# A change to a kernel

A Trainium2 kernel in Tile for eight cores. Each change is traced through the code before it is run; then its result is given, and at the end why.

## The inputs

From the reference program:

~~~python
D_MODEL = 1024
BATCH = 1
SEQ = 256
DEPTH = 2
GRID_W = 64
CTX_LEN = 256
EPS = 1e-6
GLA_HEADS = 4
GLA_DK = 64
GLA_DV = 128
GLA_GATE_RANK = 16
GLA_GATE_NORM = 16.0
GLA_CHUNK = 64
MLA_HEADS = 4
MLA_NOPE = 128
MLA_ROPE = 64
MLA_V = 128
MLA_Q_RANK = 256
MLA_KV_RANK = 128
MLA_SCALE = (MLA_NOPE + MLA_ROPE) ** -0.5
ROPE_BASE = 10000.0
Q_BLOCK = 128
GLA_QK_W = GLA_HEADS * GLA_DK
GLA_V_W = GLA_HEADS * GLA_DV
MLA_V_W = MLA_HEADS * MLA_V
D_MIX = GLA_V_W + MLA_V_W
IN_PARTS = (('gla_q', GLA_QK_W), ('gla_k', GLA_QK_W), ('gla_v', GLA_V_W),
            ('gla_gf', GLA_GATE_RANK), ('gla_gb', GLA_GATE_RANK), ('gla_r', GLA_V_W),
            ('mla_cq', MLA_Q_RANK), ('mla_ckv', MLA_KV_RANK), ('mla_kr', MLA_ROPE))
D_IN = sum(w for _, w in IN_PARTS)
ALL_PARTS = tuple(n for n, _ in IN_PARTS)
CTX_STATE_PARTS = ('gla_k', 'gla_v', 'gla_gf', 'gla_gb', 'mla_ckv', 'mla_kr')
D_FF_DENSE = 2816
N_EXPERTS = 8
TOP_K = 2
D_FF_EXPERT = 3584
N_MOE = DEPTH // 2
def setup_float32(seed: int = 0) -> dict:
    key = jax.random.key(0)
    ks = iter(jax.random.split(key, 32))
    nrm = lambda shape, scale: jax.random.normal(next(ks), shape, jnp.float32) * scale
    gain = lambda shape: 1.0 + 0.02 * jax.random.normal(next(ks), shape, jnp.float32)
    D = D_MODEL
    return {
        'x': nrm((BATCH, SEQ, D), 1.0),
        'c': nrm((BATCH, D), 1.0),
        'ctx': nrm((BATCH, CTX_LEN, D), 1.0),
        'c_ctx': nrm((D,), 1.0),
        'w_mod': nrm((DEPTH, D, 6 * D), 0.5 * D ** -0.5),
        'b_mod': nrm((DEPTH, 6 * D), 0.02),
        'ln1_g': gain((DEPTH, D)),
        'ln2_g': gain((DEPTH, D)),
        'w_in': nrm((DEPTH, D, D_IN), D ** -0.5),
        'w_gla_g2': nrm((DEPTH, 2, GLA_GATE_RANK, GLA_QK_W), GLA_GATE_RANK ** -0.5),
        'b_gla_g2': nrm((DEPTH, 2, GLA_QK_W), 0.1),
        'gla_norm_g': gain((DEPTH, GLA_DV)),
        'mla_q_norm_g': gain((DEPTH, MLA_Q_RANK)),
        'w_uq': nrm((DEPTH, MLA_Q_RANK, MLA_HEADS * (MLA_NOPE + MLA_ROPE)), MLA_Q_RANK ** -0.5),
        'mla_kv_norm_g': gain((DEPTH, MLA_KV_RANK)),
        'w_ukv': nrm((DEPTH, MLA_KV_RANK, MLA_HEADS * (MLA_NOPE + MLA_V)), MLA_KV_RANK ** -0.5),
        'w_out': nrm((DEPTH, D_MIX, D), D_MIX ** -0.5),
        'ffn_w_gate': nrm((N_DENSE, D, D_FF_DENSE), D ** -0.5),
        'ffn_w_up': nrm((N_DENSE, D, D_FF_DENSE), D ** -0.5),
        'ffn_w_down': nrm((N_DENSE, D_FF_DENSE, D), D_FF_DENSE ** -0.5),
        'router_w': nrm((N_MOE, D, N_EXPERTS), D ** -0.5),
        'exp_w_gate': nrm((N_MOE, N_EXPERTS, D, D_FF_EXPERT), D ** -0.5),
        'exp_w_up': nrm((N_MOE, N_EXPERTS, D, D_FF_EXPERT), D ** -0.5),
        'exp_w_down': nrm((N_MOE, N_EXPERTS, D_FF_EXPERT, D), D_FF_EXPERT ** -0.5),
        'final_norm_g': gain((D,)),
    }
def setup_float32(seed=0):
    import zlib
    import numpy as np
    out = dict(_drawn_inputs(seed))
    spreads = {}
    factors = {'ln1_g': 4.993,
     'ln2_g': 4.263,
     'b_gla_g2': 4.007,
     'gla_norm_g': 6.498,
     'mla_q_norm_g': 8.0,
     'mla_kv_norm_g': 8.0,
     'final_norm_g': 2.855}
    for name, (base, spread) in spreads.items():
        noise = np.random.default_rng([zlib.crc32(name.encode()), seed]).standard_normal(out[name].shape)
        drawn = base * np.exp(spread * noise) if base else spread * noise
        out[name] = jnp.asarray(drawn.astype(out[name].dtype))
    for name, factor in factors.items():
        out[name] = (out[name] * factor).astype(out[name].dtype)
    return out
def setup_inputs():
    return {k: jnp.asarray(v).astype(jnp.bfloat16) for k, v in setup_float32(0).items()}
~~~

## The kernel

This version passes the check below. Parts that the changes do not touch are left out, as marked.

~~~python
import ml_dtypes
import numpy as np
import concourse.bass as bass
from concourse import mybir
BF = mybir.dt.bfloat16
F16 = mybir.dt.float16
F32 = mybir.dt.float32
FR = mybir.dt.float32r
I32 = mybir.dt.int32
A = mybir.AluOpType
ACT = mybir.ActivationFunctionType
AX = mybir.AxisListType
SH8 = ("core_a", "core_b", "hbm")
SH4 = ("core_b", "hbm")
SHA = ("core_a", "core_b")
EPS = 1e-6
SCALE = 192.0 ** -0.5
KB = 1024
def input_shard_spec():
    return {
        "w_gla_g2": (None, None, None, SH4),
        "b_gla_g2": (None, None, SH4),
# ... lines 23 to 33 left out
N_FR = 10
N_CONST = 13
def const_tables():
    t = np.zeros((128, N_CONST * 128), np.float32)
    blk = lambda i: t[:, i * 128:(i + 1) * 128]
    r = np.arange(128)
    blk(C_I)[:] = np.eye(128)
# ... lines 41 to 51 left out
    for d in range(64):
        rot[d, d] = 1.0
        if d % 32 < 16:
            rot[d + 16, 64 + d] = -1.0
        else:
            rot[d - 16, 64 + d] = 1.0
    blk(C_U)[:] = (r[:, None] < r[None, :])
# ... lines 59 to 66 left out
    cs[64:128, :256] = np.concatenate([np.sin(ar), np.sin(ar), np.sin(ac), np.sin(ac)])
    return t, cs
def kernel(tc, ins, outs):
    nc = tc.nc
    V, S, T, GP, SP = nc.vector, nc.scalar, nc.tensor, nc.gpsimd, nc.sync
    G = [list(range(8))]
    SYNC = mybir.DependencyInfo(mybir.DependencyClass.Sync, mybir.DependencyReason.DATA)
# ... lines 74 to 76 left out
    with sp_cm as sp, ar_cm as ar, ps_cm as pp, tc.manual_schedule():
        def at(slot, shape, dt, name, off=0):
            return ar.tile(shape, dt, name=name, offset=slot * 8 * KB + off)
        def bank(dt=F32):
            return pp.tile([128, 512 if dt in (F32, FR) else 1024], dt, name="bank", tag="bank")
        def mm(out, lhsT, rhs, start, stop):
            return T.matmul(out, lhsT=lhsT, rhs=rhs, start=start, stop=stop)
        gate = [None]
        def dma(eng, out, in_):
            i = eng.dma_start(out=out, in_=in_)
            if gate[0] is not None:
                tc.add_manual_dep(i.ins, gate[0].ins.name, SYNC, reason="keep the DMA queue free for exchanges")
            return i
        rc0 = at(11, [128, 8, 2, 2], F32, "rc0", off=5504)
        rcm = at(11, [128, 8, 10, 2], F32, "rcm", off=5632)
# ... lines 92 to 96 left out
        tmr = sp.tile([128, 2, 1024], BF, name="tmr")
        tmc = sp.tile([128, 2, 16], BF, name="tmc")
        rc7 = [sp.tile([128, 8, 2, 32], F16, name=f"rc7_{i}") for i in range(4)]
        outall = sp.tile([128, 2, 1024], BF, name="outall")
        crow = sp.tile([16, 128], BF, name="crow")
# ... lines 102 to 112 left out
        identb = sp.tile([128, 128], BF, name="identb")
# ... lines 114 to 118 left out
        wg2b = sp.tile([128, 2, 128], BF, name="wg2b")
        GP.memset(wg2b[:], 0.0)
        vr1 = sp.tile([128, 128], BF, name="vr1")
        vr2 = sp.tile([18, 128], BF, name="vr2")
# ... lines 123 to 129 left out
        epsc = sp.tile([128, 1], F32, name="epsc")
        V.memset(epsc[:], EPS)
        junkw = sp.tile([128, 512], BF, name="junkw")
        V.memset(junkw[:], 0.0)
        def warm(n):
            ps = bank()
            for i in range(n):
                mm(ps[:], junkw[:, 0:128], junkw[:], i == 0, i == n - 1)
        psc = bank(BF)
        T.transpose(psc[:, 0:16], crow[:], identb[0:16, 0:16])
        cT = sp.tile([128, 16], F32, name="cT")
        V.tensor_copy(cT[:], psc[:, 0:16])
        csg = sp.tile([128, 16], F32, name="csg")
# ... lines 143 to 147 left out
        c4 = sp.tile([128, 8, 4], F16, name="c4")
        cTv = cT[:].rearrange("p (c k) -> p k c", c=2)
        V.tensor_copy(c4[:, :, 0:2], cTv)
        V.tensor_tensor(c4[:, :, 2:4], cTv, c4[:, :, 0:2], A.subtract)
        def mod_mm(psv, w, t0, t1):
            for t in range(t0, t1):
                for k in range(8):
                    mm(psv[:, t, :], w[:, k, t * 128:(t + 1) * 128], c4[:, k, :], k == 0, k == 7)
        def mod_sum(psv, ntile, o):
            sb = sp.tile([128, ntile, 2], F32, name=f"ms{ntile}")
            V.tensor_copy(sb[:], psv[:, :, 2:4])
            return V.tensor_tensor(o, psv[:, :, 0:2], sb[:], A.add)
        allrecv = [rc0[:], rcm[:], h2all[:], hall[:], tmr[:], tmc[:], outall[:]] + \
            [t[:] for t in rc1[0] + rc1[1] + rc3 + rc7]
        with tc.collective(replica_groups=G, shared_outs=allrecv, sems=26) as cc:
            semi = iter(cc.sems)
            def send(dst, src, **kw):
                s = next(semi)
                n = cc.remote_dma_broadcast_einops(dst, src, remote_sem=s, **kw)
                return dst, s, n
            def recv(h):
                dst, s, n = h
                cc.wait_inc(s, n, acquire=[dst])
            ss = sp.tile([128, 4], F32, name="ss")
            rs = sp.tile([128, 4], F32, name="rs")
            rsh = sp.tile([128, 4], F16, name="rsh")
            rsl = sp.tile([128, 4], F32, name="rsl")
            dg = actf[:].rearrange("p a c -> p (a c)")[:, 0:1024].rearrange("p (t h c) -> p t h c", t=4, h=2)
            def squares(c):
                a_, b_ = 2 * c, 2 * c + 1
                junk = at(19, [128, 1024], BF, f"junk{a_}")
                S.activation(junk[:], xt[:, a_, :], ACT.Square, accum_out=ss[:, a_:a_ + 1])
                junk = at(19, [128, 1024], BF, f"junk{b_}", off=2048)
                V.scalar_tensor_tensor(junk[:], xt[:, b_, :], 1.0, xt[:, b_, :], A.mult, A.mult,
                                       accum_out=ss[:, b_:b_ + 1])
            def rstds(c):
                s2 = slice(2 * c, 2 * c + 2)
                S.activation(rs[:, s2], ss[:, s2], ACT.Ln, scale=1.0 / 1024, bias=epsc[:])
                S.activation(rs[:, s2], rs[:, s2], ACT.Exp, scale=-0.5)
                V.tensor_copy(rsh[:, s2], rs[:, s2])
                V.tensor_tensor(rsl[:, s2], rs[:, s2], rsh[:, s2], A.subtract)
# ... lines 189 to 192 left out
            m0 = sp.tile([128, 2, 2], F32, name="m0")
# ... lines 194 to 206 left out
            def load_win(l, dst, sel):
                v = ins["w_in"][l].rearrange("(k p) c -> p k c", p=128)
                for i in sel:
                    dma(SP, dst[:, :, dst_[i]:dst_[i] + wid[i]], v[:, :, bass.ds(offs[i], wid[i])])
# ... lines 211 to 216 left out
            cbt = sp.tile([128, N_CONST * 128], BF, name="cbt")
# ... lines 218 to 224 left out
            cs = sp.tile([128, 512], F32, name="cs")
# ... lines 226 to 238 left out
            def load_ffn():
                dma(SP, wfg, ins["ffn_w_gate"][0].rearrange("(k p) c -> p k c", p=128))
                dma(SP, wfu, ins["ffn_w_up"][0].rearrange("(k p) c -> p k c", p=128))
                dma(SP, wfd[:, 0:2, :], ins["ffn_w_down"][0, 0:256].rearrange("(k p) c -> p k c", p=128))
                dma(SP, wfd[0:96, 2, :], ins["ffn_w_down"][0, 256:352])
# ... lines 244 to 263 left out
            done = [0]
            def load_pieces(cnt, g=None):
                gate[0] = g
                for n, off, kind, e, i, shape, src, sl in pieces[done[0]:done[0] + cnt]:
                    if (kind, e, i) not in etile:
                        etile[kind, e, i] = at(slots[n], shape, BF, f"e{kind}{e}{i}", off=off)
                    dma(SP, etile[kind, e, i][:, sl, :], src)
                done[0] += cnt
# ... lines 272 to 279 left out
            vT = sp.tile([128, 144], F32, name="vT")
            V.tensor_copy(vT[:], psv1[:, 0:144])
            vT1, vT2 = vT[:, 0:128], vT[:, 128:144]
            bc2 = lambda ap, n: ap.unsqueeze(2).to_broadcast([128, n, 2])
            rstds(1)
            for t in range(2, 4):
# ... lines 286 to 288 left out
            b1[0] = sp.tile([128, 8, 2], F32, name="b1_0")
            a1[0] = sp.tile([128, 8, 2], F32, name="a1_0")
            recv(hnd0)
            r0 = rc0[:].rearrange("p r t c -> p (r t) c")
            V.tensor_tensor(b1[0][:], r0[:, 0:8, :], bc2(vT1[:, 0:8], 8), A.add)
            tmpa = sp.tile([128, 8, 2], F32, name="tmpa")
            V.tensor_tensor(tmpa[:], r0[:, 8:16, :], bc2(vT1[:, 8:16], 8), A.add)
            V.scalar_tensor_tensor(a1[0][:], tmpa[:], 1.0, bc2(vT1[:, 96:104], 8), A.add, A.mult)
            cst = sp.tile([128, N_FR * 128], FR, name="cst")
            cb = lambda i, n=1: cst[:, i * 128:(i + n) * 128]
            cbf = lambda i, n=1: cbt[:, i * 128:(i + n) * 128]
            GP.tensor_copy(w0[:, :, 0:128], wi0[:, :, 0:128])
            GP.tensor_copy(w0[:, :, 384:448], wi0[:, :, 384:448])
            GP.tensor_copy(cst[:], cbt[:, 0:N_FR * 128])
            wg2r = sp.tile([128, 2, 128], FR, name="wg2r")
            GP.tensor_copy(wg2r[:], wg2b[:])
            GP.tensor_copy(w0[:, :, 128:256], wi0[:, :, 128:256])
            wkvr = sp.tile([128, 2, 256], FR, name="wkvr")
            wuqr = sp.tile([128, 2, 2, 128], FR, name="wuqr")
            wr2 = sp.tile([128, 2, 2, 128], FR, name="wr2")
            GP.tensor_copy(w0[:, :, 256:384], wi0[:, :, 256:384])
            def fold_kv(l):
                GP.tensor_scalar(wkvr[:, l, :], wukvb[:, l, :], vT2[:, 14 + l:15 + l], None, A.mult)
            def fold_q(l):
                for k in range(2):
                    g = vT2[:, 10 + 2 * l + k:11 + 2 * l + k]
                    GP.tensor_scalar(wuqr[:, l, k, :], wuqb[:, l, k, 0:128], g, None, A.mult)
                    GP.tensor_scalar(wr2[:, l, k, 0:64], wuqb[:, l, k, 128:192], g, None, A.mult)
                    src = wuqb[:, l, k, 128:192].rearrange("p (h a d) -> p h a d", h=2, a=2)
                    dst = wr2[:, l, k, 64:128].rearrange("p (h a d) -> p h a d", h=2, a=2)
                    GP.tensor_scalar(dst[:, :, 0, :], src[:, :, 1, :], g, -1.0, A.mult, A.mult)
                    GP.tensor_scalar(dst[:, :, 1, :], src[:, :, 0, :], g, None, A.mult)
            wi1 = at(15, [128, 8, 512], BF, "wi1")
            rtb = sp.tile([128, 8, 8], BF, name="rtb")
            h0 = at(3, [128, 8, 512], FR, "h0")
            def norm0():
                for c in range(2):
                    for f0 in range(0, 8, 2):
                        ps = bank()
                        for f in (f0, f0 + 1):
                            for t in range(2):
                                o = ps[:, (f - f0) * 256 + t * 128:(f - f0) * 256 + (t + 1) * 128]
                                xs = xt[:, 2 * c + t, f * 128:(f + 1) * 128]
                                mm(o, xs, dg[:, 2 * c + t, 0, :], True, False)
                                mm(o, xs, dg[:, 2 * c + t, 1, :], False, True)
                        for f in (f0, f0 + 1):
                            src = ps[:, (f - f0) * 256:(f - f0 + 1) * 256]
                            dst = h0[:, f, c * 256:(c + 1) * 256]
                            if (f // 2) % 2 == 0:
                                V.tensor_scalar(dst, src, a1[0][:, f, c:c + 1], b1[0][:, f, c:c + 1], A.mult, A.add)
                            else:
                                S.activation(dst, src, ACT.Identity, scale=a1[0][:, f, c:c + 1], bias=b1[0][:, f, c:c + 1])
            ones = cb(C_ONE)
            onesb = cbf(C_ONE)
            identh = sp.tile([128, 128], F16, name="identh")
            V.tensor_copy(identh[:], identb[:])
            c80 = sp.tile([128, 1], F32, name="c80")
            V.memset(c80[:], 80.0)
            mixs = [sp.tile([128, 8, 64], F16, name="mix0"), sp.tile([128, 8, 32], F16, name="mix1")]
            mr = sp.tile([128, 10, 2], F32, name="mr")
            SC = 16
            def scr(i, nm, dt=F32, w=512):
                return ar.tile([128, w], dt, name=nm, offset=int(SC * 8 * KB + i * 2 * KB))
            def proj(ps, w, c, h, n, mid=None):
                for a_ in range(0, n, 256):
                    for k in range(8):
                        mm(ps[:, a_:a_ + 256], w[:, k, c:c + 128], h(k, a_, a_ + 256), k == 0, k == 7)
                    if mid is not None and a_ == 0:
                        mid()
            def mods():
                ps = bank()
                psv = ps[:, 0:40].rearrange("p (t c) -> p t c", c=4)
                mod_mm(psv, wmr, 0, 10)
                sb = scr(0, "mrs", F32, w=20)
                sbv = sb[:].rearrange("p (t c) -> p t c", c=2)
                V.tensor_copy(sbv, psv[:, :, 2:4])
                return V.tensor_tensor(mr[:], psv[:, :, 0:2], sbv, A.add)
            def gla(l, h, w, nq):
                L = f"g{l}"
                nb = nq // 128
                v4 = lambda t: t[:].rearrange("p (b d) -> p b d", d=128)
                n4 = lambda t: t[:, 0:nq].rearrange("p (b d) -> p b d", d=128)
                gF = scr(3, L + "gF", FR)
                gB = scr(4, L + "gB", FR)
                SS = scr(10, L + "SS", FR)
                ss3 = SS[:].rearrange("p (c d) -> p c d", d=128)
                ss3f = SS[:].bitcast(F32).rearrange("p (c d) -> p c d", d=128)
                cod = scr(0, L + "cod", FR)
                V.memset(cod[:].bitcast(F32), 1.0)
                GP.memset(gF[:].bitcast(F32), 0.0)
                GP.memset(gB[:].bitcast(F32), 0.0)
                GP.memset(ss3f[0:64, 2, :], 0.0)
                GP.memset(ss3f[64:128, 3, :], 0.0)
                psA = bank()
                proj(psA, w, 384, h, 512)
                S.copy(cod[0:32, :], psA[0:32, :])
                psB, psP = bank(), bank()
                def gates():
                    for b in range(4):
                        mm(psP[:, b * 128:(b + 1) * 128], cod[:, b * 128:(b + 1) * 128], wg2r[:, l, :], True, True)
                proj(psB, w, 0, h, 512, gates)
                lse = scr(1, L + "lse")
                S.activation(lse[:], psP[:], ACT.Abs)
                S.activation(lse[:], lse[:], ACT.Exp, scale=-1.0)
                S.activation(lse[:], lse[:], ACT.Ln, bias=1.0)
                qk = scr(5, L + "qk", FR)
                S.copy(qk[:], psB[:])
                mn = scr(2, L + "mn")
                V.tensor_scalar(mn[:], psP[:], 0.0, None, A.min)
                V.tensor_tensor(v4(gF)[:, :, 0:64], v4(mn)[:, :, 0:64], v4(lse)[:, :, 0:64], A.subtract)
                V.tensor_tensor(v4(gB)[:, :, 64:128], v4(mn)[:, :, 64:128], v4(lse)[:, :, 64:128], A.subtract)
                psVt, ps3, psk = bank(), bank(), bank()
                def rests():
                    mm(v4(ps3)[:, :, 0:64], cb(C_RF), v4(gF)[:, :, 0:64], True, True)
                    mm(v4(ps3)[:, :, 64:128], cb(C_RB), v4(gB)[:, :, 64:128], True, True)
                    for b in range(4):
                        mm(psk[:, b * 128:(b + 1) * 128], qk[:, b * 128:(b + 1) * 128], cb(C_EK), True, True)
# ... lines 406 to 420 left out
                S.activation(e2[:], ps2[:], ACT.Exp, scale=1.0 / 16)
                vv = scr(9, L + "vv", FR)
                S.copy(vv[:], psV[:])
                hb_ = scr(11, L + "half", F32, w=8)
                V.tensor_scalar(hb_[0:64, 0:nb], n4(ps2)[0:64, :, 127], 0.5, None, A.mult)
                V.tensor_scalar(hb_[64:128, 0:nb], n4(ps2)[64:128, :, 0], 0.5, None, A.mult)
                x1 = scr(2, L + "x1")
                V.tensor_tensor(n4(x1), n4(ps2), hb_[:, 0:nb].unsqueeze(2).to_broadcast([128, nb, 128]), A.subtract)
                V.tensor_scalar(x1[:, 0:nq], x1[:, 0:nq], 640.0, -640.0, A.min, A.max)
                mm(psq[:, 0:nq], cb(C_EQ), qk[:, 0:nq], True, True)
                mm(psk2[:, 0:nq], cb(C_EK), qk[:, 0:nq], True, True)
                kv = bank()
                for c in range(4):
                    mm(kv[:, c * 128:(c + 1) * 128], v4(kh)[:, c, :], v4(vv)[:, c, :], True, True)
                kvc = lambda c: kv[:, c * 128:(c + 1) * 128]
                eq = scr(1, L + "eq")
                S.activation(eq[:, 0:nq], x1[:, 0:nq], ACT.Exp, scale=1.0 / 16)
                ek = scr(0, L + "ek")
                S.activation(ek[:, 0:nq], x1[:, 0:nq], ACT.Exp, scale=-1.0 / 16)
                qt = scr(12, L + "qt", FR)
                kt = scr(3, L + "kt", FR)
                qh = scr(4, L + "qh", FR)
                V.tensor_tensor(qh[:, 0:nq], psq[:, 0:nq], e2[:, 0:nq], A.mult)
                V.tensor_tensor(qt[:, 0:nq], psq[:, 0:nq], eq[:, 0:nq], A.mult)
                V.tensor_tensor(kt[:, 0:nq], psk2[:, 0:nq], ek[:, 0:nq], A.mult)
                psD = bank()
                proj(psD, w, 256, h, nq)
                lr = scr(15, L + "lr")
                S.activation(lr[:, 0:nq], psD[:, 0:nq], ACT.Relu, bias=c80[:])
                S.activation(lr[:, 0:nq], lr[:, 0:nq], ACT.Exp, scale=-1.0, bias=c80[:])
                S.activation(lr[:, 0:nq], lr[:, 0:nq], ACT.Ln, bias=1.0)
                S.activation(lr[:, 0:nq], lr[:, 0:nq], ACT.Exp, scale=-1.0)
                pf, pb = bank(), bank()
                for b in range(nb):
                    c = slice(b * 128, (b + 1) * 128)
                    mm(pf[:, c], kt[0:64, c], qt[0:64, c], True, True)
                for b in range(nb):
                    c = slice(b * 128, (b + 1) * 128)
                    mm(pb[:, c], kt[64:128, c], qt[64:128, c], True, True)
                warm(5 if l == 0 else 3)
                seqf = [2, 3, 0, 1]
                seqb = [3, 2, 1, 0]
                for i in range(3):
                    f, fn, b, bn = seqf[i], seqf[i + 1], seqb[i], seqb[i + 1]
                    V.scalar_tensor_tensor(ss3[0:64, fn, :], ss3f[0:64, f, :], e2[0:64, f * 128 + 127:f * 128 + 128],
                                           kvc(f)[0:64, :], A.mult, A.add)
                    V.scalar_tensor_tensor(ss3[64:128, bn, :], ss3f[64:128, b, :], e2[64:128, b * 128:b * 128 + 1],
                                           kvc(b)[64:128, :], A.mult, A.add)
                amf = scr(7, L + "amf", FR)
                amb = scr(8, L + "amb", FR)
                mk = lambda i: cbf(i).unsqueeze(1).to_broadcast([128, nb, 128])
                V.tensor_tensor(n4(amf), n4(pf), mk(C_TF), A.mult)
                V.tensor_tensor(n4(amb), n4(pb), mk(C_TB), A.mult)
                rg = scr(16, L + "rg")
                V.scalar_tensor_tensor(rg[:, 0:nq], psD[:, 0:nq], vT2[:, 8 + l:9 + l], lr[:, 0:nq], A.mult, A.mult)
                po = bank()
                for b in range(nb):
                    c = slice(b * 128, (b + 1) * 128)
                    mm(po[:, c], ss3[:, b, :], qh[:, c], True, False)
                    mm(po[:, c], v4(vv)[:, b, :], amf[:, c], False, False)
                    mm(po[:, c], v4(vv)[:, b, :], amb[:, c], False, True)
                sq = scr(5, L + "sq", FR)
                S.activation(sq[:, 0:nq], po[:, 0:nq], ACT.Square)
                V.tensor_tensor(rg[:, 0:nq], po[:, 0:nq], rg[:, 0:nq], A.mult)
                psR = bank()
                mm(psR[:, 0:nq], ones, sq[:, 0:nq], True, True)
                if l:
                    warm(4)
                ln_ = scr(2, L + "ln")
                S.activation(ln_[:, 0:nq], psR[:, 0:nq], ACT.Ln, scale=1.0 / 128, bias=epsc[:])
                S.activation(ln_[:, 0:nq], ln_[:, 0:nq], ACT.Exp, scale=-0.5)
                mv = mixs[l][:].rearrange("p s (c i) -> p c s i", i=32)
                for c in range(nq // 256):
                    t3 = lambda t: t[:, c * 256:(c + 1) * 256].rearrange("p (s i) -> p s i", i=32)
                    V.tensor_tensor(mv[:, c], t3(rg), t3(ln_), A.mult)
            def mla(l, h, w, nq):
                L = f"m{l}"
                nblk = nq // 128
                if l == 0:
                    fold_kv(0)
                    fold_q(0)
                    fold_kv(1)
                    fold_q(1)
                psA, psB, psC0, psS = bank(), bank(), bank(), bank()
                proj(psA, w, 0, h, 512)
                sqk = scr(0, L + "sqk", FR)
                S.activation(sqk[:], psA[:], ACT.Square)
                proj(psB, w, 384, h, 512, lambda: mm(psS[:], ones, sqk[:], True, True))
                rk = scr(1, L + "rk")
                S.activation(rk[:], psS[:], ACT.Ln, scale=1.0 / 128, bias=epsc[:])
                S.activation(rk[:], rk[:], ACT.Exp, scale=-0.5)
                ckn = scr(2, L + "ckn", FR)
                V.tensor_tensor(ckn[:], psA[:], rk[:], A.mult)
                krs = scr(3, L + "krs", FR)
                V.tensor_copy(krs[:], psB[:])
                psK, psKn = bank(), bank()
                def keys():
                    mm(psKn[:], wkvr[:, l, 0:128], ckn[:], True, True)
                    mm(psK[:], cb(C_ROT), krs[:], True, True)
                proj(psC0, w, 128, h, nq)
                cq0 = scr(8, L + "cq0", FR)
                sq0 = scr(10, L + "sqq0", FR)
                cq1 = scr(9, L + "cq1", FR)
                sq1 = scr(11, L + "sqq1", FR)
                V.tensor_copy(cq0[:, 0:nq], psC0[:, 0:nq])
                S.activation(sq0[:, 0:nq], psC0[:, 0:nq], ACT.Square)
                psC1, psVv, psK2 = bank(), bank(), bank()
                def vals():
                    for b in range(4):
                        mm(psVv[:, b * 128:(b + 1) * 128], ckn[:, b * 128:(b + 1) * 128], wkvr[:, l, 128:256], True, True)
                    mm(psK2[:], cb(C_D), kx[:], True, True)
                if nq > 256:
                    proj(psC1, w, 256, h, nq, keys)
                else:
                    proj(psC1, w, 256, h, nq)
                    keys()
# ... lines 537 to 565 left out
                sc, mxs, Ps = {}, {}, {}
                k0 = lambda b: 0 if b < 2 else 256
                def score(b):
                    q = slice(b * 128, (b + 1) * 128)
                    p = bank()
                    n = 512 - k0(b)
                    mm(p[:, 0:n], Qn[:, q], Kn[:, k0(b):512], True, False)
                    mm(p[:, 0:n], Q2[:, q], K2[:, k0(b):512], False, True)
                    sc[b] = p
                def rowmax(b):
                    n = 512 - k0(b)
                    mx = sp.tile([128, 4], F32, name=L + f"mx{b}", tag=f"mx{b}")
                    V.reduce_max(mx[:, 0:1], sc[b][:, 0:n], axis=AX.X)
                    V.tensor_scalar(mx[:, 1:2], mx[:, 0:1], rq[:, 2 * b:2 * b + 1], -1.0, A.mult, A.mult)
                    P = scr([15, 15.5, 0, 0.5][b], L + f"P{b}", F16)
                    S.activation(P[:, 0:n], sc[b][:, 0:n], ACT.Exp, scale=rq[:, 2 * b:2 * b + 1], bias=mx[:, 1:2],
                                 accum_out=mx[:, 2:3])
                    mxs[b], Ps[b] = mx, P
                def norm(b):
                    n = 512 - k0(b)
                    mx, P = mxs[b], Ps[b]
                    V.reciprocal(mx[:, 3:4], mx[:, 2:3])
                    dn = scr([3, 3.25, 3.5, 3.75][b], L + f"dn{b}", F16, w=128)
                    V.tensor_scalar(dn[:], identh[:], mx[:, 3:4], None, A.mult)
                    dns[b] = dn
                dns = {}
                pT = {}
                def trans(b):
                    psT = bank()
                    nkb = (512 - k0(b)) // 128
                    for j in range(nkb):
                        mm(psT[:, j * 128:(j + 1) * 128], Ps[b][:, j * 128:(j + 1) * 128], dns[b][:], True, True)
                    PT = scr([16, 16.5, 1, 1.5][b], L + f"PT{b}", F16)
                    (S.copy if b % 2 else V.tensor_copy)(PT[:, 0:nkb * 128], psT[:, 0:nkb * 128])
                    pT[b] = PT
                psO = {}
                mv = mixs[l][:].rearrange("p s (c i) -> p c s i", i=32)
                def pv(b):
                    c = b // 2
                    if c not in psO:
                        psO[c] = bank()
                    q = slice((b % 2) * 128, (b % 2) * 128 + 128)
                    nkb = (512 - k0(b)) // 128
                    for j in range(nkb):
                        vb = k0(b) // 128 + j
                        mm(psO[c][:, q], Vt[:, vb * 128:(vb + 1) * 128], pT[b][:, j * 128:(j + 1) * 128], j == 0, j == nkb - 1)
                    if b % 2:
                        (S.copy if c else V.tensor_copy)(mv[:, c], psO[c][:, 0:256].rearrange("p (s i) -> p s i", i=32))
                for b in range(nblk):
                    score(b)
                rowmax(0)
                rowmax(1)
                norm(0)
                if nblk > 2:
                    rowmax(2)
                norm(1)
                if nblk > 2:
                    rowmax(3)
                trans(0)
                if nblk > 2:
                    norm(2)
                trans(1)
                if nblk > 2:
                    norm(3)
                pv(0)
                if nblk > 2:
                    trans(2)
                pv(1)
                if nblk > 2:
                    trans(3)
                    pv(2)
                    pv(3)
            def mixing(l, h, w, nq):
                with tc.If(pid < 4) as cmp:
                    if l == 0:
                        norm0()
                        load_ffn()
                    gla(l, h, w, nq)
                with cmp.Else():
                    if l == 0:
                        norm0()
                        load_ffn()
                    mla(l, h, w, nq)
            x4 = lambda t: t.rearrange("p f (c i) -> p f c i", i=32)
            def bch(ap, fs, c):
                return ap[:, fs, 0:c].unsqueeze(3).to_broadcast([128, fs.stop - fs.start, c, 32])
            HALF = [slice(0, 4), slice(4, 8)]
            QUART = [slice(2 * i, 2 * i + 2) for i in range(4)]
            def gated_add(x, pss, g, nt, nm):
                c = nt // 32
                t = sp.tile([128, 8, nt], F32, name=nm + "t", tag="nxa")
                sq = sp.tile([128, 8, nt], BF, name=nm + "sq", tag="nsq")
                for i, fs in enumerate(QUART):
                    V.tensor_tensor(x4(t[:, fs, :]), x4(pss[i]), bch(g, fs, c), A.mult)
                    V.tensor_tensor(x[:, fs, :], x[:, fs, :], t[:, fs, :], A.add)
                    S.activation(sq[:, fs, :], x[:, fs, :], ACT.Square)
                return sq
            def gated_norm(x, pss, g, nt, nm):
                sq = gated_add(x, pss, g, nt, nm)
                ps = bank()
                for f in range(8):
                    mm(ps[:, 0:nt], onesb, sq[:, f, :], f == 0, f == 7)
                r = sp.tile([128, nt], F32, name=nm + "rstd", tag="nrstd")
                S.activation(r[:], ps[:, 0:nt], ACT.Ln, scale=1.0 / 1024, bias=epsc[:])
                S.activation(r[:], r[:], ACT.Exp, scale=-0.5)
                return r
            def modulate(out, x, r, nt, a, b, nm, after=None):
                c = nt // 32
                xa = sp.tile([128, 8, nt], F32, name=nm + "xa", tag="nxa")
                for i, fs in enumerate(HALF):
                    V.tensor_tensor(x4(xa[:, fs, :]), x4(x[:, fs, :]), bch(a, fs, c), A.mult)
                last = None
                for i, fs in enumerate(HALF):
                    V.tensor_tensor(xa[:, fs, :], xa[:, fs, :], r[:].unsqueeze(1).to_broadcast([128, 4, nt]), A.mult)
                    last = V.tensor_tensor(x4(out[:, fs, :]), x4(xa[:, fs, :]), bch(b, fs, c), A.add)
                    if after:
                        after(i, fs)
                return last
            mixing(0, lambda k, a, b: h0[:, k, a:b], w0, 512)
            def out_proj(l, nt, after=None):
                hs_ = []
                last = None
                mx = mixs[l][:].rearrange("p s t -> p (s t)")
                n = 8 * nt
                for p in range(4):
                    pt = scr(4 + p, f"op{l}_{p}", F16, w=2 * n)
                    for f2 in range(2):
                        f = 2 * p + f2
                        pd = bank()
                        mm(pd[:, 0:n], wout[l][:, f * 128:(f + 1) * 128], mx, True, True)
                        last = (S.copy if f2 == 0 else V.tensor_copy)(pt[:, f2 * n:(f2 + 1) * n], pd[:, 0:n])
                    hs_.append(send(rc1[l][p][:], pt[:].rearrange("p (f s c) -> p f s c", f=2, s=8),
                                    rearrange="R p f S c -> S p R f c"))
                if after:
                    after(last)
                return hs_
            def gather_sum(hs_, rc, nt, sel=range(4)):
                px = []
                for p in sel:
                    ps = bank()
                    px.append(ps[:, 0:2 * nt].rearrange("p (f t) -> p f t", t=nt))
                    recv(hs_[p])
                    for r_ in range(8):
                        mm(px[-1], identh[:], rc[p][:, r_, :, :], r_ == 0, r_ == 7)
                return px
            GP.memset(wi1[:, :, 448:512], 0.0)
            hop = out_proj(0, 64)
            mri = mods()
            he = send(rcm[:], mr[:], repeat="R p t c -> S p R t c")
            load_pieces(3, mri)
            xres = sp.tile([128, 8, 64], F32, name="xres0")
            psx = bank(BF)
            for f in range(8):
                T.transpose(psx[:, f * 64:(f + 1) * 64], xo[:, f * 128:(f + 1) * 128], identb[0:64, 0:64])
            S.copy(xres[:].rearrange("p f t -> p (f t)"), psx[:, 0:512])
            recv(he)
            mod = {}
            mtile = sp.tile([128, 80, 2], F32, name="mtile")
            for p in range(2, 6):
                d = mtile[:, (p - 2) * 8:(p - 1) * 8, :]
                V.tensor_tensor(d.rearrange("p (r t) c -> p r t c", t=4), rcm[:, 2 * (p - 2):2 * (p - 1), 0:4, :],
                                vT1[:, p * 8:(p + 1) * 8].rearrange("p (r t) -> p r t", t=4).unsqueeze(3)
                                .to_broadcast([128, 2, 4, 2]), A.add)
                mod[0, p] = d
            def gain(l, p, gcol, nm):
                o = sp.tile([128, 8, 2], F32, name=nm)
                V.scalar_tensor_tensor(o[:], mod[l, p], 1.0, bc2(vT1[:, gcol:gcol + 8], 8), A.add, A.mult)
                return o
            a2 = [gain(0, 4, 112, "a2_0"), None]
            op = gather_sum(hop, rc1[0], 64)
            x1 = xres
            h2 = sp.tile([128, 8, 64], F16, name="h2s0", tag="hsend")
            r = gated_norm(x1, op, mod[0, 2], 64, "n2_0")
            S.preload_act_table_set("silu_and_others")
            hs_ = []
            def send_h2(i, fs):
                hs_.append(send(h2all[:, i], h2[:, fs, :], repeat="R p f c -> S p R f c"))
            warm(18)
            last = modulate(h2, x1, r, 64, a2[0], mod[0, 3], "n2_0", send_h2)
            d = mtile[:, 32:80, :]
            V.tensor_tensor(d.rearrange("p (r t) c -> p r t c", t=6), rcm[:, :, 4:10, :],
                            vT1[:, 48:96].rearrange("p (r t) -> p r t", t=6).unsqueeze(3)
                            .to_broadcast([128, 8, 6, 2]), A.add)
            for p in range(6):
                mod[1, p] = mtile[:, 32 + p * 8:40 + p * 8, :]
            a1[1] = gain(1, 1, 104, "a1_1")
            a2[1] = gain(1, 4, 120, "a2_1")
            b1[1] = mod[1, 0]
            b2 = [mod[0, 3], mod[1, 3]]
            g1 = [mod[0, 2], mod[1, 2]]
            g2 = [mod[0, 5], mod[1, 5]]
            gate[0] = last
            load_win(1, wi1, [0, 1, 2, 3, 4])
            dma(SP, wout[1][:], ins["w_out"][1])
            dma(SP, rtb[:], ins["router_w"][0].rearrange("(k p) e -> p k e", p=128))
            load_pieces(6, last)
            MT = [128, 128, 96]
            h2k = lambda k: h2all[:, k // 4, :, k % 4, :]
            recv(hs_[0])
            pg0 = bank()
# ... lines 766 to 772 left out
            for ft in range(3):
                m = MT[ft]
                k1 = 4 if ft == 0 else 0
                pg, pu = (pg0, pu0) if ft == 0 else (bank(), bank())
                for k in range(k1, 8):
                    mm(pg[0:m, :], wfg[:, k, ft * 128:ft * 128 + m], h2k(k), k == 0, k == 7)
# ... lines 779 to 786 left out
            for p in range(4):
                pt = scr(4 + p, f"part{p}", F16, w=1024)
                for f2 in range(2):
                    f = 2 * p + f2
                    pd = bank()
                    for ft in range(3):
                        m = MT[ft]
                        mm(pd[:], wfd[0:m, ft, f * 128:(f + 1) * 128], actf[0:m, ft, :], ft == 0, ft == 2)
                    lastc = (S.copy if f2 == 0 else V.tensor_copy)(pt[:, f2 * 512:(f2 + 1) * 512], pd[:])
                hp.append(send(rc3[p][:], pt[:].rearrange("p (f s c) -> p f s c", f=2, s=8),
                               rearrange="R p f S c -> S p R f c"))
                if p == 3:
                    load_pieces(3, lastc)
            px = gather_sum(hp, rc3, 64)
            x2 = x1
            r = gated_norm(x2, px, g2[0], 64, "r1")
            h1 = sp.tile([128, 8, 64], F16, name="h1s", tag="hsend")
            hs_ = []
            def send_h1(i, fs):
                hs_.append(send(hall[:, i], h1[:, fs, :], repeat="R p f c -> S p R f c"))
            warm(20)
            last = modulate(h1, x2, r, 64, a1[1], b1[1], "n1_1", send_h1)
            load_pieces(11, last)
            def hx(k, a, b):
                c, r0_, r1_ = a // 256, (a % 256) // 32, (a % 256) // 32 + (b - a) // 32
                return hall[:, k // 4, r0_:r1_, k % 4, c * 32:(c + 1) * 32]
            recv(hs_[0])
            recv(hs_[1])
            mixing(1, hx, wi1, 256)
            def after_op1(last):
                load_pieces(4, last)
            hop = out_proj(1, 32, after_op1)
            warm(4)
            x3 = x2[:, :, 0:32]
            op = gather_sum(hop, rc1[1], 32)
            r = gated_norm(x3, op, g1[1], 32, "r2")
            hb = sp.tile([128, 8, 32], BF, name="hb")
            hf = sp.tile([128, 8, 32], F32, name="hf")
            warm(4)
            modulate(hf, x3, r, 32, a2[1], b2[1], "n2_1")
            hh = sp.tile([128, 8, 32], F16, name="hh")
# ... lines 828 to 830 left out
            tc_ = sp.tile([16, 2, 16], BF, name="tc_")
# ... lines 832 to 835 left out
            lgt = sp.tile([16, 2, 8], F32, name="lgt")
            V.tensor_copy(lgt[:], psl[0:16, 0:16].rearrange("p (j e) -> p j e", e=8))
            m8 = sp.tile([16, 2, 8], F32, name="m8")
            for j in range(2):
                V.max(m8[:, j, :], lgt[:, j, :])
            w12 = sp.tile([16, 2, 2], F32, name="w12")
            dd = sp.tile([16, 2, 2], F32, name="dd")
            V.tensor_tensor(dd[:, :, 0:1], m8[:, :, 1:2], m8[:, :, 0:1], A.subtract)
            S.activation(dd[:, :, 0:1], dd[:, :, 0:1], ACT.Exp)
            V.tensor_scalar(dd[:, :, 1:2], dd[:, :, 0:1], 1.0, None, A.add)
            V.reciprocal(w12[:, :, 0:1], dd[:, :, 1:2])
            V.tensor_tensor(w12[:, :, 1:2], w12[:, :, 0:1], dd[:, :, 0:1], A.mult)
            cmb = sp.tile([16, 2, 2, 8], F32, name="cmb")
# ... lines 849 to 856 left out
            for j in range(2):
# ... lines 858 to 860 left out
                S.copy(tm[:, j, 512:1024], pst[0:16, 512:1024])
                tml = (V.tensor_copy if j else S.copy)(tm[:, j, 0:512], pst[0:16, 0:512])
            htm = send(tmr[:], tm[:], repeat="R p j c -> S (R p) j c")
            S.preload_act_table_set("silu_and_others")
            load_pieces(32 - done[0], tml)
            eb = [bank() for _ in range(8)]
            for t in eb:
                mm(t[:], junkw[:, 0:128], junkw[:], True, True)
            recv(htc)
            MS = 16
            def msc(off, shape, dt, nm):
                return ar.tile(shape, dt, name=nm, offset=MS * 8 * KB + off)
            ex = pid // 2 * 2
            msk = sp.tile([128, 2, 2], BF, name="msk")
            mskf = sp.tile([128, 2, 2], F32, name="mskf")
# ... lines 876 to 883 left out
            cnt = sp.tile([128, 4], I32, name="cnt")
            V.tensor_scalar(cnt[:, 0:2], psp[:, 4:6], 16.0, None, A.max)
            big = sp.tile([128, 2], F32, name="big")
            V.tensor_scalar(big[:], psp[:, 4:6], 128.0, None, A.is_gt)
            V.tensor_tensor(big[:, 0:1], big[:, 0:1], big[:, 1:2], A.max)
            V.tensor_scalar(cnt[:, 2:3], big[:, 0:1], 112.0, 16.0, A.mult, A.add)
            V.tensor_scalar(cnt[:, 3:4], big[:, 0:1], 240.0, 16.0, A.mult, A.add)
            pos = sp.tile([128, 2, 2], F32, name="pos")
            posi = V.tensor_copy(pos[:], psp[:, 0:4].rearrange("p (j e) -> p j e", e=2))
# ... lines 893 to 895 left out
            def select(dst, e, val):
                for j in range(2):
                    V.tensor_scalar(dst[e][:, j, :], iota, pos[:, j, e:e + 1], val[:, j, e:e + 1], A.is_equal, A.mult)
# ... lines 899 to 907 left out
            def dmm(r, out, lhsT, rhs, start, stop):
                return T.matmul(out.shape_from_register(srs[r]), lhsT=lhsT, rhs=rhs.shape_from_register(srs[r]),
                                start=start, stop=stop)
            recv(htm)
            hs = [msc((4 + 4 * e) * KB, [128, 8, 256], BF, f"hs{e}") for e in range(2)]
            def gather(e):
                for f in range(0, 8, 2):
                    ps = eb[4 * e + f // 2]
                    for f2 in range(2):
                        for j in range(2):
                            dmm(e, ps[:, f2 * 256:(f2 + 1) * 256], tmr[:, j, (f + f2) * 128:(f + f2 + 1) * 128],
                                sel[e][:, j, :], j == 0, j == 1)
                    (S.copy if f % 4 else V.tensor_copy)(hs[e][:, f:f + 2, :].rearrange("p f c -> p (f c)"), ps[:])
            gather(0)
            for i in range(3):
                mm(eb[7][:], junkw[:, 0:128], junkw[:], True, True)
            gather(1)
            cw = sp.tile([128, 2, 2], F32, name="cw")
            def weights():
                V.tensor_copy(cw[:], tmc[:, :, bass.ds(ex, 2)])
                V.tensor_tensor(cw[:], cw[:], tmc[:, :, bass.ds(ex + 8, 2)], A.add)
                select(selw, 0, cw)
            am = [msc((12 + 7 * e) * KB, [128, 14, 256], BF, f"am{e}") for e in range(2)]
            nb_ = 0
            for e in range(2):
                for a_ in range(7):
# ... lines 934 to 949 left out
                    if q == 1 or a_ == 6:
                        load_pieces(min(4 if q else 2, 44 - done[0]))
            S.preload_act_table_set("natural_log_exp_and_others")
            swt = [msc((30 + e) * KB, [128, 2, 256], BF, f"swt{e}") for e in range(2)]
# ... lines 954 to 962 left out
            DB = [eb[4], eb[5], eb[0], eb[3]]
            cps = [S.copy, V.tensor_copy]
            def down(u):
                f, e = u // 2, u % 2
                py = DB[u % 4]
                for k in range(14):
                    dmm(e, py[:, 0:256], etile["d", e, f // 2][:, k, f % 2 * 128:(f % 2 + 1) * 128], am[e][:, k, :],
                        k == 0, k == 13)
                yst[u] = msc(4 * KB + u % 4 * 512, [128, 256], BF, f"yst{u}")
                cps[u % 2](yst[u][:], py[:, 0:256])
            def turn(u):
                e = u % 2
                pt = eb[6 + u % 2]
                mm(pt[:, 0:128], yst[u][:, 0:128], identb[:], True, True)
                dmm(2, pt[:, 128:256], yst[u][:, 128:256], identb[:], True, True)
                ysl[u] = msc(6 * KB + u % 4 * 512, [128, 256], BF, f"ysl{u}")
                cps[1 - u % 2](ysl[u][:], pt[:, 0:256])
# ... lines 980 to 1001 left out
            t4 = sp.tile([128, 8, 32], F32, name="t4", tag="nxa")
            sq = sp.tile([128, 8, 32], BF, name="sq4", tag="nsq")
            xb = sp.tile([128, 8, 32], BF, name="xb")
            psf = bank()
            psts = [bank(BF), bank(BF)]
            def turn_out(f):
                T.transpose(psts[f // 4][0:32, f % 4 * 128:(f % 4 + 1) * 128], xb[:, f, :], identb[:])
            for p, fs in enumerate(QUART):
                (px,) = gather_sum(hp, rc7, 32, [p])
                V.tensor_tensor(t4[:, fs, :], px, g2[1][:, fs, 0:1].to_broadcast([128, 2, 32]), A.mult)
                V.tensor_tensor(x3[:, fs, :], x3[:, fs, :], t4[:, fs, :], A.add)
                S.activation(sq[:, fs, :], x3[:, fs, :], ACT.Square)
                V.tensor_tensor(xb[:, fs, :], x3[:, fs, :], gf[:, fs].unsqueeze(2).to_broadcast([128, 2, 32]), A.mult)
# ... lines 1015 to 1022 left out
            rf = sp.tile([32, 1], F32, name="rf")
# ... lines 1024 to 1033 left out
            for j in range(2):
                recv(hos[j])
                (SP if j else S).dma_start(out=ov[j], in_=outall[:, j, :])
~~~

## The check

Each version is built for the chip and then run in the instruction-level simulator with its race detector on. The run must end, and the outputs must be finite and agree with the reference within bounds. A version can fail by a data race, a semaphore race, a deadlock, NaN or inf, wrong values, a read of memory that it has not written, or a refusal by the build. The simulator fills memory that was never written with NaN and refuses most reads of bytes that still belong to an earlier tile. Tile gives a tile its slot at its first write; tiles of one tag take their slots in the order in which the code first writes them, while other ready work may be reordered; a deadlock over slots is found when the kernel is built.

## Change 1, to the kernel above

~~~diff
--- before.py
+++ after.py
@@ -355,14 +355,16 @@
                         mm(ps[:, a_:a_ + 256], w[:, k, c:c + 128], h(k, a_, a_ + 256), k == 0, k == 7)
                     if mid is not None and a_ == 0:
                         mid()
-            def mods():
+            def mods(L):
                 ps = bank()
                 psv = ps[:, 0:40].rearrange("p (t c) -> p t c", c=4)
                 mod_mm(psv, wmr, 0, 10)
-                sb = scr(0, "mrs", F32, w=20)
-                sbv = sb[:].rearrange("p (t c) -> p t c", c=2)
-                V.tensor_copy(sbv, psv[:, :, 2:4])
-                return V.tensor_tensor(mr[:], psv[:, :, 0:2], sbv, A.add)
+                def total():
+                    sb = scr(0, L + "mrs", F32, w=20)
+                    sbv = sb[:].rearrange("p (t c) -> p t c", c=2)
+                    V.tensor_copy(sbv, psv[:, :, 2:4])
+                    V.tensor_tensor(mr[:], psv[:, :, 0:2], sbv, A.add)
+                return total
             def gla(l, h, w, nq):
                 L = f"g{l}"
                 nb = nq // 128
@@ -457,7 +459,11 @@
                 for b in range(nb):
                     c = slice(b * 128, (b + 1) * 128)
                     mm(pb[:, c], kt[64:128, c], qt[64:128, c], True, True)
-                warm(5 if l == 0 else 3)
+                if l == 0:
+                    total = mods(L)
+                    warm(2)
+                else:
+                    warm(3)
                 seqf = [2, 3, 0, 1]
                 seqb = [3, 2, 1, 0]
                 for i in range(3):
@@ -486,6 +492,8 @@
                 mm(psR[:, 0:nq], ones, sq[:, 0:nq], True, True)
                 if l:
                     warm(4)
+                if l == 0:
+                    total()
                 ln_ = scr(2, L + "ln")
                 S.activation(ln_[:, 0:nq], psR[:, 0:nq], ACT.Ln, scale=1.0 / 128, bias=epsc[:])
                 S.activation(ln_[:, 0:nq], ln_[:, 0:nq], ACT.Exp, scale=-0.5)
@@ -613,6 +621,8 @@
                         (S.copy if c else V.tensor_copy)(mv[:, c], psO[c][:, 0:256].rearrange("p (s i) -> p s i", i=32))
                 for b in range(nblk):
                     score(b)
+                if l == 0:
+                    total = mods(L)
                 rowmax(0)
                 rowmax(1)
                 norm(0)
@@ -621,6 +631,8 @@
                 norm(1)
                 if nblk > 2:
                     rowmax(3)
+                if l == 0:
+                    total()
                 trans(0)
                 if nblk > 2:
                     norm(2)
@@ -709,10 +721,8 @@
                         mm(px[-1], identh[:], rc[p][:, r_, :, :], r_ == 0, r_ == 7)
                 return px
             GP.memset(wi1[:, :, 448:512], 0.0)
-            hop = out_proj(0, 64)
-            mri = mods()
             he = send(rcm[:], mr[:], repeat="R p t c -> S p R t c")
-            load_pieces(3, mri)
+            hop = out_proj(0, 64, lambda last: load_pieces(3, last))
             xres = sp.tile([128, 8, 64], F32, name="xres0")
             psx = bank(BF)
             for f in range(8):
~~~

### Trace

1. The diff, hunk by hunk.
- `mods(L)`: the matmuls stay. The drain becomes a closure `total()` with an F32 tile at `scr(0, L + "mrs")`, 20 words, which writes `mr`. One PSUM tile of tag "bank" stays open between the two calls.
- gla, `l == 0`: `mods(L)` and `warm(2)` replace `warm(5)`.
- gla, `l == 0`: `total()` follows the `psR` matmul.
- mla, `l == 0`: `mods(L)` follows the scores.
- mla, `l == 0`: `total()` sits between `rowmax(3)` and `trans(0)`.
- tail: `he` is sent before `out_proj(0, 64, ...)`, and `load_pieces(3, last)` is gated by the last copy of `out_proj`.

2. Are the operands of the moved `mods` legal and written? `mod_mm` reads `wmr` and `c4`. `c4` is written near the top by Vector. The load of `wmr` is in left-out lines, but the older call site came later in the program, and the pieces were gated on the end of `mods`. The new gate is the last copy of `out_proj`, still after `mods` in both branches. The output is fp32 PSUM, 10 tiles x 4 columns in columns 0 to 39 of one bank. Vector reads `psv[:, :, 2:4]`, and then `psv[:, :, 0:2]` with `sbv` in SBUF: one PSUM input, as the Trainium skill's PSUM page requires. The groups for t = 0..9 run one after another. A later start clears bits in the bank but not data, so closed groups keep their sums.

3. gla, PSUM: can the open bank starve the rotation? Eight live tiles are possible, as `eb` takes eight. From `kv` on, the allocations are `kv`, `psD`, `pf`, `pb`, the mods bank, the warm bank, `po`, `psR`: eight in all. The next request is in `out_proj`, after `total()` has read the mods bank. No request in between needs the mods bank back, so this closes by the count.

4. gla, SBUF: who owns `scr(0)` when `total()` runs? First `cod`, then `ek`. The last reader of `ek` is `V.tensor_tensor(kt[:, 0:nq], psk2[:, 0:nq], ek[:, 0:nq], A.mult)`, well before `total()` and on the same engine as the new write. No printed line after it reads an older tile at index 0 (some of gla's lines are left out, before this point). The bytes are offset 16*8 KB + 0 to +80. This closes: both earlier owners are finished before.

5. mla, PSUM: the scores take four banks (b = 0..3, `nblk` = 512/128 = 4), mods a fifth. `total()` comes before `trans(0)` takes a sixth. `rowmax` takes no bank. So the count alone holds nothing up.

6. mla, SBUF: who owns `scr(0)` when `total()` runs? `scr(i, ...)` gives offset `SC * 8 * KB + i * 2 * KB`. In `rowmax`: `P = scr([15, 15.5, 0, 0.5][b], L + f"P{b}", F16)`, 512 F16 words = 1024 bytes.
- b = 0: index 15, bytes 30720 to 31743 from the slot start.
- b = 1: index 15.5, bytes 31744 to 32767.
- b = 2: index 0, bytes 0 to 1023.
- b = 3: index 0.5, bytes 1024 to 2047.
For b = 2, n = 512 - 256 = 256, so 512 bytes of P2 are written and read, bytes 0 to 511.
`sb = scr(0, L + "mrs", F32, w=20)` is bytes 0 to 79. It lies inside P2's live bytes.

7. Is P2 finished by then? The order for `nblk` = 4 is: rowmax(0), rowmax(1), norm(0), rowmax(2), norm(1), rowmax(3), `total()`, trans(0), norm(2), trans(1), norm(3), pv(0), trans(2). P2 is written in rowmax(2) by `S.activation(P[:, 0:n], ...)` before `total()`. It is read in trans(2) by `mm(psT[:, ...], Ps[b][:, j * 128:(j + 1) * 128], dns[b][:], True, True)` for j = 0 and 1, after `total()`. So P2 is live across the new write. Column 0 to 39 of its F16 words share bytes with `mrs`, and j = 0 reads them.

8. What happens to the first write of `mrs`? It is `V.tensor_copy(sbv, psv[:, :, 2:4])`. The tile gets its place at this write, and an overlapping tile's release depends on all its accessors, trans(2)'s matmuls included. So the Vector copy waits for trans(2) on TensorE.

9. Can trans(2) go ahead? It reads `dns[2]`, written in norm(2) by `V.tensor_scalar(dn[:], identh[:], mx[:, 3:4], None, A.mult)`, together with `V.reciprocal`. Both are on Vector and stand after `total()` in the code. Might the scheduler lift norm(2) over the blocked copy? The kernel opens with `tc.manual_schedule()`, which points to the written order per engine, and the Vector queue is strict FIFO by the Trainium skill's page on PSUM. Then the cycle is: mrs copy -> release of P2 -> trans(2) -> norm(2) -> after the mrs copy on Vector. If norm(2) were lifted ahead, the conflict would dissolve into a delay. If the placement did not wait for the release, trans(2) would read bytes that `mrs` has taken over. The written order makes the cycle the likelier outcome.

10. Does layer 1 have the same problem? `if l == 0:` guards every new call, and with `nq` = 256 there is no P2. Only core ids 4 to 7 take the Else branch, but both branches are built for every core.

11. The tail: `he` now sends `mr` first. Both branches write all of `mr` through `mr[:]` before the If ends, so the source has a writer on either path. `next(semi)` hands out the same number of semaphores, in one order on all cores, and `recv(he)` uses its own handle. `out_proj` calls `after(last)` with the p = 3 copy, so `load_pieces(3, last)` has a real instruction as its gate. `mri` has no reader left in the printed lines.

12. Weighing: the gla half closes on `ek`'s last reader. The mla half puts `mrs` on top of live P2, and under the written order Vector waits for a matmul that waits for Vector. A cycle over a place in memory is found when the kernel is built, before any value is computed. Second is a refused read of P2's bytes as another tile's data. The forecast is a deadlock.

Verdict before the run: it deadlocks (chance of passing: 8 in 100).

### Result

The version deadlocked.

~~~text
concourse.bass_interp.DeadlockException: Deadlock detected!
Tile m0mrs_1029 (needed by I-1030, InstTensorCopy from kernel.py::365) is waiting for a slot of tag 'offset=131072 bytes=96 bufs=1 align_bytes=32' of pool 'arena' (bufs=1); live tiles on the bytes of that tag's free slots: m0P2_1019.
If tiles on the same bytes must be live at the same time, give one of them other bytes, for example with offset= or a larger ring window.
Core 0, ins I-1031, InstTensorTensor from kernel.py::366 deadlocked waiting for instruction I-1030, InstTensorCopy from kernel.py::365 to complete in instruction I-1031
Core 0, ins I-1038, InstTensorCopy from kernel.py::607 deadlocked waiting for instruction I-1031, InstTensorTensor from kernel.py::366 to start in instruction I-1038
Core 0, ins I-1039, InstReciprocal from kernel.py::595 deadlocked waiting for instruction I-1038, InstTensorCopy from kernel.py::607 to start in instruction I-1039
Core 0, ins I-1041, InstTensorScalarPtr from kernel.py::597 deadlocked waiting for instruction I-1039, InstReciprocal from kernel.py::595 to complete in instruction I-1041
Core 0, ins I-1049, InstReciprocal from kernel.py::595 deadlocked waiting for instruction I-1041, InstTensorScalarPtr from kernel.py::597 to start in instruction I-1049
Core 0, ins I-1051, InstTensorScalarPtr from kernel.py::597 deadlocked waiting for instruction I-1049, InstReciprocal from kernel.py::595 to complete in instruction I-1051
Core 0, ins I-1053, InstMatmult from kernel.py::83 deadlocked waiting for instruction I-1038, InstTensorCopy from kernel.py::607 to complete in instruction I-1053
Core 0, ins I-1054, InstMatmult from kernel.py::83 deadlocked waiting for instruction I-1038, InstTensorCopy from kernel.py::607 to complete in instruction I-1054
Core 0, ins I-1054, InstMatmult from kernel.py::83 deadlocked waiting for instruction I-1053, InstMatmult from kernel.py::83 to start in instruction I-1054
Core 0, ins I-1055, InstMatmult from kernel.py::83 deadl
~~~

## Trying a fix

Steps 6 to 9 found this fault: m0mrs_1029 waits at offset 131072 for live m0P2_1019, and copy I-1030 holds the Vector chain through I-1051. The message is cut at I-1055. A repair needs other bytes; index 1 has no live reader in either arm.

~~~diff
--- before.py
+++ after.py
@@ -361,5 +361,5 @@
                 mod_mm(psv, wmr, 0, 10)
                 def total():
-                    sb = scr(0, L + "mrs", F32, w=20)
+                    sb = scr(1, L + "mrs", F32, w=20)
                     sbv = sb[:].rearrange("p (t c) -> p t c", c=2)
                     V.tensor_copy(sbv, psv[:, :, 2:4])
~~~

In mla, PT2 takes index 1 only in trans(2), after total(), so it waits for mrs without a cycle. Vt is still read after PT2, so it cannot lie there. In gla, eq at index 1 is last read by the qt product. The risks are a left-out tile in mla at index 1, though its readers should precede total(), and a fault hidden in the earlier send of mr. Both look small. Chance of passing: 86 in 100.

The patched version passed the check.

The pass confirms that `mrs` at index 1 closes no cycle in either arm; the patched version was not run on a chip. The patch cures the fault for the check and keeps every moved call. `PT2` now follows `mrs` on its bytes, as Vector's written order already had it. That index 1 had no other live reader rested partly on left-out lines. Other bytes were not the only possible repair, as the try had it: `total()` placed after `trans(2)` in `mla` would stand behind P2's last readers, but would give up its earlier place.

## Why change 1 failed

The deciding rule, that the first write to a tile waits for the live tiles on its bytes, comes from the message. It becomes a deadlock when the last use of such a tile itself needs that first write or work held behind it, here later work of the writing engine. In the kernel before the change, `mods()` ran after `out_proj`, when P2 was already dead.

On a chip. The build stops while the instructions are being ordered, so no program exists and nothing reaches a chip.

The trace in hindsight. Steps 6 to 9 decided it. One sentence of step 9 was false: lifting `norm(2)` alone over the blocked copy would not have dissolved the cycle. On TensorE, `trans(2)` stands behind `pv(0)` in written order, and the message shows matmuls of `pv(0)`, I-1053 and I-1054, waiting for I-1038, the Vector copy of `trans(0)`, which also stands behind `total()`. The message settles step 9's doubt whether Vector work would be lifted over the blocked copy: it waited in written order. It also settles the other branch of step 9, reading overwritten bytes, which did not occur. Step 2 on the load of `wmr` and step 4 on gla's index 0 partly rested on left-out lines. The patched version keeps the moved calls, and its pass is consistent with step 2; in gla it uses index 1, so it does not test step 4.

To carry over. When a scratch tile at a fixed offset moves earlier in a hand-ordered schedule, list the tiles live on its bytes at the new place, and check whether their last uses wait, directly or through another engine, on the new first write or on work held behind it.
